# A change to a kernel

A Trainium2 kernel in raw Bass. Each change is traced through the code before it is run; then its result is given, and at the end why.

## The inputs

From the reference program:

~~~python
D_MODEL = 1024
BATCH = 1
SEQ = 2048
DEPTH = 1
HEAD_DIM = 64
N_Q_HEADS = 8
N_KV_HEADS = 2
GROUP = N_Q_HEADS // N_KV_HEADS
ATTN_WIDTH = N_Q_HEADS * HEAD_DIM
KV_WIDTH = N_KV_HEADS * HEAD_DIM
WINDOW = 128
BLOCK = 128
ROT_DIM = HEAD_DIM // 4
ROPE_THETA = 500000.0
CONV_WIDTH = D_MODEL - ATTN_WIDTH
CONV_K = 3
MIX_WIDTH = ATTN_WIDTH + CONV_WIDTH
IN_SPLITS = [ATTN_WIDTH, KV_WIDTH, KV_WIDTH, ATTN_WIDTH,
             CONV_WIDTH, CONV_WIDTH, CONV_WIDTH, CONV_WIDTH]
IN_WIDTH = sum(IN_SPLITS)
EPS = 1e-5
kernel_name = "hybrid_swa_sink_shortconv_block"
_drawn_inputs = setup_inputs
def setup_inputs(seed: int = 0) -> dict:
    key = jax.random.key(seed)
    ks = jax.random.split(key, 8)
    f32 = jnp.float32
    x = jax.random.normal(ks[0], (BATCH, SEQ, D_MODEL), f32)
    norm_g = 1.0 + 0.02 * jax.random.normal(ks[1], (D_MODEL,), f32)
    w_in = jax.random.normal(ks[2], (D_MODEL, IN_WIDTH), f32) * D_MODEL ** -0.5
    sinks = 0.5 * jax.random.normal(ks[3], (N_Q_HEADS,), f32)
    conv_w = jax.random.normal(ks[4], (CONV_K, CONV_WIDTH), f32) * CONV_K ** -0.5
    w_out = jax.random.normal(ks[5], (MIX_WIDTH, D_MODEL), f32) * MIX_WIDTH ** -0.5
    final_g = 1.0 + 0.02 * jax.random.normal(ks[6], (D_MODEL,), f32)
    return {"x": x, "norm_g": norm_g, "w_in": w_in, "sinks": sinks,
            "conv_w": conv_w, "w_out": w_out, "final_g": final_g}
def setup_inputs(seed=0):
    import zlib
    import numpy as np
    out = dict(_drawn_inputs(seed))
    spreads = {}
    factors = {'norm_g': 3.397, 'sinks': 64.0, 'final_g': 7.503}
    for name, (base, spread) in spreads.items():
        noise = np.random.default_rng([zlib.crc32(name.encode()), seed]).standard_normal(out[name].shape)
        drawn = base * np.exp(spread * noise) if base else spread * noise
        out[name] = __import__('jax').numpy.asarray(drawn.astype(out[name].dtype))
    for name, factor in factors.items():
        out[name] = (out[name] * factor).astype(out[name].dtype)
    return out
~~~

## The kernel

This version passes the check below.

~~~python
from contextlib import ExitStack
import concourse.bass as bass
from concourse import mybir
ALU = mybir.AluOpType
ACT = mybir.ActivationFunctionType
F32 = mybir.dt.float32
F32R = mybir.dt.float32r
P = 128
D_MODEL = 1024
SEQ = 2048
HEAD_DIM = 64
N_Q_HEADS = 8
N_KV_HEADS = 2
GROUP = N_Q_HEADS // N_KV_HEADS
CONV_K = 3
ROT_DIM = HEAD_DIM // 4
EPS = 1e-5
SCALE = HEAD_DIM ** -0.5
MASKED = -3.0e38
T = 512
CHUNKS = SEQ // T
BLOCKS = T // P
KT = D_MODEL // P
PAIRS = N_Q_HEADS // 2
CONVS = 4
UNITS = N_KV_HEADS * BLOCKS
COL = {"Q": 0, "K": 4, "V": 5, "A": 6, "B": 10, "C": 14, "H": 18, "G": 22}
ITEMS = [("K", 0), ("V", 0), ("Q", 0), ("Q", 1),
         ("H", 0), ("C", 0), ("G", 0), ("B", 0),
         ("Q", 2), ("Q", 3),
         ("H", 1), ("C", 1), ("G", 1), ("B", 1),
         ("H", 2), ("C", 2), ("G", 2), ("B", 2),
         ("A", 0), ("A", 1),
         ("H", 3), ("C", 3), ("G", 3),
         ("A", 2), ("A", 3), ("B", 3)] + [("O", m) for m in range(KT)]
N = len(ITEMS)
N_IN = N - KT
RING3 = [j % 3 for j in range(N - 1)] + [1]
MADE = [i for i in ITEMS if i[0] in "BA"]
MIX_TILE = {i: (i[1] if i[0] == "A" else PAIRS + i[1]) for i in MADE}
GATES = [i for i in ITEMS if i[0] in "GA"]
ROPED = [i for i in ITEMS if i[0] in "KQ"]
KQV = [i for i in ITEMS if i[0] in "KQV"]
FROM_ACT = [i for i in ITEMS if i[0] in "KVQHGA"]
V_TURN = 3
HEAD = 10
QK_SLOT = [7 + 2 * u for u in range(UNITS)]
TURN_SLOT = [s + 2 for s in QK_SLOT]
PV_SLOT = [s + 3 for s in QK_SLOT]
SQUARE_SLOT = [14 + k for k in range(KT)]
SUM_SLOT, SPREAD_SLOT, COPY_SLOT = 23, 25, N_IN + 1
HIGH_SLOT = [N_IN] + [N_IN + k for k in range(KT - 1)]
LOW_SLOT = [s + 1 for s in HIGH_SLOT]
R_SUM_SLOT, R_SPREAD_SLOT = 2, 4
FINISH_SLOT = [5, 5, 6, 6, 7, 7, 8, 8]
STEPS_ROPE = 4
STEPS_CONV = 6
STEPS_H = 2
STEPS_TRIANGLE = 4
def at(c, per, k):
    return c * per + k
def primed(c, per, k):
    return c * per + per + k
def wait_alone(eng, sem, value, passed):
    eng.wait_ge(sem, value)
    eng.sem_inc(passed, 1)
def before(j):
    for back in (0, 1):
        for i in range(j - 1 if not back else N - 1, -1, -1):
            if RING3[i] == RING3[j]:
                return i, back
def hybrid_layer(nc, x_t, g_in_t, w_items, sinks, taps_t, g_fin_t, rope, out_t):
    with ExitStack() as ctx:
        def sb(name, shape, dt=F32):
            return ctx.enter_context(nc.sbuf_tensor(name, shape, dt))
        def ps(name, shape):
            return ctx.enter_context(nc.psum_tensor(name, shape, F32))
        def sem(name):
            return ctx.enter_context(nc.semaphore(name))
        w_raw = sb("w_raw", [P, 3, KT, P])
        w_split = sb("w_split", [P, 2, 2, KT, P], F32R)
        xn_hi = sb("xn_hi", [P, KT, T], F32R)
        xn_lo = sb("xn_lo", [P, KT, T], F32R)
        mix_hi = sb("mix_hi", [P, KT, T], F32R)
        mix_lo = sb("mix_lo", [P, KT, T], F32R)
        x_next = sb("x_next", [P, KT, T])
        h = sb("h", [P, KT, T])
        q_st = sb("q_st", [P, N_Q_HEADS, T], F32R)
        k_st = sb("k_st", [P, 4, P + T], F32R)
        v_st = sb("v_st", [P, 1 + BLOCKS, N_KV_HEADS, 2, HEAD_DIM], F32R)
        rope_t = sb("rope_t", [P, 2, T])
        kq_raw = sb("kq_raw", [P, 2, T])
        rot_a = sb("rot_a", [P, T])
        rot_b = sb("rot_b", [P, T])
        probs = sb("probs", [P, GROUP, P])
        pt_hi = sb("pt_hi", [P, 2, GROUP, P], F32R)
        pt_lo = sb("pt_lo", [P, 2, GROUP, P], F32R)
        attn = sb("attn", [P, PAIRS, T])
        by_r = sb("by_r", [P, T])
        u = sb("u", [P, CONV_K - 1 + T])
        u_tail = sb("u_tail", [P, CONVS, CONV_K - 1])
        y = sb("y", [P, T])
        th = sb("th", [P, T])
        sq = sb("sq", [P, 2, T])
        acc = sb("acc", [P, T])
        r_all = sb("r_all", [P, T])
        ones = sb("ones", [P, 1])
        ident = sb("ident", [P, P])
        own = sb("own", [P, P], mybir.dt.int32)
        before_bias = sb("before_bias", [P, 1])
        g_in = sb("g_in", [P, KT])
        g_fin = sb("g_fin", [P, KT])
        taps = sb("taps", [P, CONV_K, CONVS])
        sink = sb("sink", [P, N_Q_HEADS])
        neg_sink = sb("neg_sink", [P, N_Q_HEADS])
        neg_max = sb("neg_max", [P, GROUP])
        score_max = sb("score_max", [P, GROUP])
        sink_off = sb("sink_off", [P, GROUP])
        sink_exp = sb("sink_exp", [P, GROUP])
        row_sum = sb("row_sum", [P, GROUP])
        denom = sb("denom", [P, GROUP])
        inv = sb("inv", [P, GROUP])
        mean = sb("mean", [P, BLOCKS])
        r = sb("r", [P, BLOCKS])
        minus_half = sb("minus_half", [P, BLOCKS])
        ps_proj = [ps(f"ps_proj{i}", [P, T]) for i in range(3)]
        ps_s = ps("ps_s", [P, 2, T])
        ps_t = ps("ps_t", [P, 2, T])
        ps_o = ps("ps_o", [P, T])
        w_in_sbuf = [sem(f"w_in_sbuf{i}") for i in range(3)]
        g_in_sbuf = sem("g_in_sbuf")
        consts_in = sem("consts_in")
        rope_in = sem("rope_in")
        x_first = [sem(f"x_first{t}") for t in range(KT)]
        x_in = sem("x_in")
        h_in_sbuf = sem("h_in_sbuf")
        stored = sem("stored")
        stored_last = sem("stored_last")
        proj_done = sem("proj_done")
        v_turned = sem("v_turned")
        qk_done = sem("qk_done")
        p_turned = sem("p_turned")
        pv_done = sem("pv_done")
        summed = sem("summed")
        spread = sem("spread")
        w_hi = sem("w_hi")
        copied = sem("copied")
        kq_hi = sem("kq_hi")
        v_hi = sem("v_hi")
        kept = sem("kept")
        before_copied = sem("before_copied")
        exp_done = sem("exp_done")
        p_ready = sem("p_ready")
        pt_hi_done = sem("pt_hi_done")
        o_copied = sem("o_copied")
        tanh_done = sem("tanh_done")
        mix_hi_done = sem("mix_hi_done")
        xn_hi_done = sem("xn_hi_done")
        r_copied = sem("r_copied")
        one_made = sem("one_made")
        squared = sem("squared")
        w_lo = sem("w_lo")
        rope_step = sem("rope_step")
        kq_lo = sem("kq_lo")
        v_lo = sem("v_lo")
        own_copied = sem("own_copied")
        scores_max = sem("scores_max")
        max_done = sem("max_done")
        off_done = sem("off_done")
        denom_done = sem("denom_done")
        inv_done = sem("inv_done")
        pt_lo_done = sem("pt_lo_done")
        o_added = sem("o_added")
        conv_step = sem("conv_step")
        silu_done = sem("silu_done")
        gated = sem("gated")
        made = sem("made")
        mix_lo_done = sem("mix_lo_done")
        xn_lo_done = sem("xn_lo_done")
        h_added = sem("h_added")
        finished = sem("finished")
        added_up = sem("added_up")
        mean_done = sem("mean_done")
        last_finished = sem("last_finished")
        signs = sem("signs")
        consts_made = sem("consts_made")
        squared_pool = sem("squared_pool")
        r_done = sem("r_done")
        rope_scaled = sem("rope_scaled")
        v_scaled = sem("v_scaled")
        h_scaled = sem("h_scaled")
        g_scaled = sem("g_scaled")
        y_scaled = sem("y_scaled")
        bias_done = sem("bias_done")
        triangle = sem("triangle")
        pool_passed = sem("pool_passed")
        dve_passed = sem("dve_passed")
        def came(j):
            return RING3[:j + 1].count(RING3[j]), RING3.count(RING3[j])
        def released(j):
            kind, n = ITEMS[j]
            if kind == "O":
                return h_added, KT, n + 1
            if kind == "C":
                return conv_step, STEPS_CONV * CONVS, STEPS_CONV * n + 2
            if kind in "KVQHGA":
                return copied, len(FROM_ACT), FROM_ACT.index(ITEMS[j]) + 1
            return made, len(MADE), MADE.index(ITEMS[j]) + 1
        def made_in(item):
            return acc if item in (("A", 2), ("A", 3)) else y
        def norm_in(c):
            return 2 * c
        def norm_fin(c):
            return 2 * c + 3
        NORMS = 2 * CHUNKS
        BY_POOL = 4
        def by_chunk(eng, slots):
            slots(0, range(HEAD), True)
            with eng.Fori(0, CHUNKS - 1) as c:
                slots(c, range(HEAD, N), False)
                slots(c + 1, range(HEAD), False)
            slots(CHUNKS - 1, range(HEAD, N), True)
        block = ctx.enter_context(nc.Block())
        @block.sync
        def _(sp):
            def load_x_first(k):
                sp.dma_start(x_next[:, k], x_t[0, :, k]).then_inc(x_first[k], 16)
            sp.dma_start(g_in[:, :], g_in_t).then_inc(g_in_sbuf, 16)
            load_x_first(0)
            def slots(c, these, edge):
                for j in these:
                    i, back = before(j)
                    count, per = came(j)
                    sp.wait_ge(w_lo, primed(c, N, i + 1 - N * back))
                    sp.dma_start(w_raw[:, RING3[j]], w_items[j]).then_inc(w_in_sbuf[RING3[j]], 16)
                    if j == 0 and these.start == 0 and edge:
                        for k in range(1, KT):
                            load_x_first(k)
                    if j == 1:
                        sp.wait_ge(rope_step, primed(c, STEPS_ROPE * len(ROPED), 0))
                        sp.dma_start(rope_t[:, :, :], rope[:, bass.ds(c, 1)].rearrange("p o a t -> p (o a) t"))\
                            .then_inc(rope_in, 16)
            by_chunk(sp, slots)
            for n in range(KT):
                sp.wait_ge(last_finished, n + 1)
                sp.dma_start(out_t[CHUNKS - 1, :, n], h[:, n]).then_inc(stored_last, 16)
            sp.wait_ge(stored_last, 16 * KT)
        @block.gpsimd
        def _(pool):
            pool.memset(u_tail[:, :, :], 0.0).then_inc(consts_made, 1)
            pool.dma_start(sink[:, :], sinks.partition_broadcast(P)).then_inc(consts_in, 16)
            pool.dma_start(g_fin[:, :], g_fin_t).then_inc(consts_in, 16)
            pool.dma_start(taps[:, :, :], taps_t).then_inc(consts_in, 16)
            pool.memset(ident[:, :], 0.0).then_inc(consts_made, 1)
            pool.memset(minus_half[:, :], -0.5).then_inc(consts_made, 1)
            pool.memset(own[:, :], 1).then_inc(consts_made, 1)
            pool.wait_ge(consts_made, 4)
            pool.affine_select(out=ident[:, :], in_=ident[:, :], compare_op=ALU.not_equal, fill=1.0,
                               base=0, pattern=[[-1, P]], channel_multiplier=1).then_inc(consts_made, 1)
            pool.affine_select(out=own[:, :], in_=own[:, :], compare_op=ALU.is_ge, fill=0,
                               base=0, pattern=[[-1, P]], channel_multiplier=1).then_inc(consts_made, 1)
            pool.memset(before_bias[:, :], MASKED).then_inc(bias_done, 1)
            pool.dma_start(h[:, :, :], x_t[0]).then_inc(h_in_sbuf, 16)
            for k in range(BY_POOL):
                pool.wait_ge(x_first[k], 16)
                pool.tensor_tensor(attn[:, k], x_next[:, k], x_next[:, k], ALU.mult).then_inc(squared_pool, 1)
            def inverse_norm(number):
                wait_alone(pool, mean_done, number, pool_passed)
                pool.tensor_tensor(r[:, :], mean[:, :], minus_half[:, :], ALU.pow).then_inc(r_done, 1)
            def was_copied(c, j):
                wait_alone(pool, copied, primed(c, len(FROM_ACT), FROM_ACT.index(ITEMS[j]) + 1), pool_passed)
            def times_r(tile, done):
                pool.tensor_tensor(tile, tile, r_all[:, :], ALU.mult).then_inc(done, 1)
            def scale_rope(c):
                wait_alone(pool, rope_in, at(c, 16, 16), pool_passed)
                wait_alone(pool, r_copied, at(c, 1, 1), pool_passed)
                pool.tensor_tensor(rope_t[:, :, :], rope_t[:, :, :],
                                   r_all[:, None, :].broadcast_to([P, 2, T]), ALU.mult)\
                    .then_inc(rope_scaled, 1)
            def scale_h(c, j):
                was_copied(c, j)
                times_r(by_r[:, :], h_scaled)
                wait_alone(pool, h_scaled, at(c, STEPS_H * CONVS, STEPS_H * ITEMS[j][1] + 1), pool_passed)
                times_r(by_r[:, :], h_scaled)
            def triangles(c, un):
                per = STEPS_TRIANGLE * UNITS
                for i, (pt, ready) in enumerate(((pt_hi, pt_hi_done), (pt_lo, pt_lo_done))):
                    wait_alone(pool, ready, at(c, UNITS, un + 1), pool_passed)
                    pool.affine_select(out=pt[:, 0], in_=pt[:, 1].bitcast(F32), compare_op=ALU.is_ge, fill=0.0,
                                       base=-1, pattern=[[0, GROUP], [-1, P]], channel_multiplier=1)\
                        .then_inc(triangle, 1)
                wait_alone(pool, triangle, at(c, per, STEPS_TRIANGLE * un + 2), pool_passed)
                for pt in (pt_hi, pt_lo):
                    pool.affine_select(out=pt[:, 1], in_=pt[:, 1].bitcast(F32), compare_op=ALU.is_ge, fill=0.0,
                                       base=0, pattern=[[0, GROUP], [1, P]], channel_multiplier=-1)\
                        .then_inc(triangle, 1)
            def slots(c, these, edge):
                for s in these:
                    if s == 1:
                        if edge:
                            inverse_norm(1)
                        scale_rope(c)
                    if s >= 1:
                        kind, n = ITEMS[s - 1]
                        if kind == "V":
                            was_copied(c, s - 1)
                            times_r(kq_raw[:, 1], v_scaled)
                        elif kind == "H":
                            scale_h(c, s - 1)
                        elif kind in "GA":
                            was_copied(c, s - 1)
                            times_r(by_r[:, :], g_scaled)
                        elif kind == "C":
                            wait_alone(pool, conv_step, primed(c, STEPS_CONV * CONVS, STEPS_CONV * n + 5),
                                       pool_passed)
                            times_r(y[:, :], y_scaled)
                    if s in TURN_SLOT:
                        triangles(c, TURN_SLOT.index(s))
                    if s == R_SUM_SLOT and not edge:
                        inverse_norm(norm_fin(c - 1))
                    if s == HEAD and not edge:
                        wait_alone(pool, xn_lo_done, at(c, KT, KT), pool_passed)
                        pool.dma_start(x_next[:, :, :], x_t[bass.ds(c + 1, 1)].rearrange("c p k t -> p (c k) t"))\
                            .then_inc(x_in, 16)
                    if s == TURN_SLOT[BLOCKS] and not edge:
                        wait_alone(pool, before_copied, at(c, UNITS, BLOCKS + 1), pool_passed)
                        pool.memset(before_bias[:, :], 0.0).then_inc(bias_done, 1)
                    if s == SUM_SLOT and not edge:
                        inverse_norm(norm_in(c + 1))
                    if s == HEAD - 1 and not edge:
                        wait_alone(pool, finished, primed(c, KT, 0), pool_passed)
                        pool.dma_start(out_t[bass.ds(c - 1, 1)].rearrange("c p k t -> p (c k) t"), h[:, :, :])\
                            .then_inc(stored, 16)
                        wait_alone(pool, stored, at(c, 16, 0), pool_passed)
                        pool.dma_start(h[:, :, :], x_t[bass.ds(c, 1)].rearrange("c p k t -> p (c k) t"))\
                            .then_inc(h_in_sbuf, 16)
            by_chunk(pool, slots)
            pool.wait_ge(mean_done, NORMS)
            pool.tensor_tensor(r[:, :], mean[:, :], minus_half[:, :], ALU.pow).then_inc(r_done, 1)
            pool.wait_ge(stored, 16 * (CHUNKS - 1))
        @block.scalar
        def _(act):
            def split_w(c, j):
                count, per = came(j)
                act.wait_ge(w_in_sbuf[RING3[j]], at(c, 16 * per, 16 * count))
                act.wait_ge(proj_done, primed(c, N, j - 1))
                act.activation(w_split[:, j % 2, 0], w_raw[:, RING3[j]], ACT.Copy).then_inc(w_hi, 1)
            def square(number, k, src):
                first = isinstance(number, int) and number == 1
                if k >= (BY_POOL + 2 if first else 2):
                    act.wait_ge(added_up, (KT - 1) * (number - 1) + max(1, k - 2))
                elif not first:
                    act.wait_ge(added_up, (KT - 1) * (number - 1))
                act.activation(sq[:, k % 2], src[:, k], ACT.Square).then_inc(squared, 1)
            def x_high(c, k):
                act.activation(xn_hi[:, k], x_next[:, k], ACT.Copy, scale=g_in[:, k:k + 1])\
                    .then_inc(xn_hi_done, 1)
            def copy_r(number):
                act.wait_ge(spread, number)
                act.activation(r_all[:, :], ps_s[:, 1], ACT.Copy).then_inc(r_copied, 1)
            def copy_out(c, j):
                kind, n = ITEMS[j]
                if (kind, n) not in FROM_ACT:
                    return
                act.wait_ge(proj_done, primed(c, N, j + 1))
                if kind in "KVQ":
                    dst = kq_raw[:, KQV.index((kind, n)) % 2]
                    if (kind, n) == ("Q", 1):
                        act.wait_ge(v_turned, at(c, 1, 1))
                else:
                    dst = by_r[:, :]
                    if kind == "G":
                        act.wait_ge(conv_step, primed(c, STEPS_CONV * CONVS, STEPS_CONV * n + 2))
                    else:
                        gates = len([i for i in ITEMS[:j] if i in GATES])
                        act.wait_ge(silu_done, primed(c, len(GATES), gates))
                act.activation(dst, ps_proj[RING3[j]][:, :], ACT.Copy).then_inc(copied, 1)
            def tanh(c, j):
                i = GATES.index(ITEMS[j])
                if i:
                    kind, n = GATES[i - 1]
                    if kind == "G":
                        act.wait_ge(gated, at(c, CONVS, n + 1))
                    else:
                        act.wait_ge(made, primed(c, len(MADE), MADE.index((kind, n)) + 1))
                act.wait_ge(g_scaled, at(c, len(GATES), i + 1))
                act.activation(th[:, :], by_r[:, :], ACT.Tanh, scale=0.5).then_inc(tanh_done, 1)
            def high_part(c, j):
                kind, n = ITEMS[j]
                if kind in "KQ":
                    i = ROPED.index((kind, n))
                    act.wait_ge(rope_step, primed(c, STEPS_ROPE * len(ROPED), STEPS_ROPE * (i + 1)))
                if kind == "K":
                    act.activation(k_st[:, :, 0:P], k_st[:, :, T:T + P].bitcast(F32), ACT.Copy)\
                        .then_inc(kept, 1)
                    act.wait_ge(kept, at(c, 2, 1))
                    for kv in range(N_KV_HEADS):
                        src = rot_a[kv * HEAD_DIM:(kv + 1) * HEAD_DIM, :]
                        for half in range(2):
                            ins = act.activation(k_st[half * HEAD_DIM:(half + 1) * HEAD_DIM, 2 * kv, P:],
                                                 src, ACT.Copy)
                    ins.then_inc(kq_hi, 1)
                elif kind == "Q":
                    act.activation(q_st[0:HEAD_DIM, 2 * n], rot_a[0:HEAD_DIM, :], ACT.Copy)
                    act.activation(q_st[HEAD_DIM:P, 2 * n + 1], rot_a[HEAD_DIM:P, :], ACT.Copy)\
                        .then_inc(kq_hi, 1)
                elif kind in "BA":
                    act.wait_ge(made, primed(c, len(MADE), MADE.index((kind, n)) + 1))
                    act.activation(mix_hi[:, MIX_TILE[kind, n]], made_in((kind, n))[:, :], ACT.Copy, scale=0.5)\
                        .then_inc(mix_hi_done, 1)
            def v_high(c):
                act.wait_ge(v_turned, at(c, 1, 1))
                act.activation(v_st[:, 0], v_st[:, BLOCKS].bitcast(F32), ACT.Copy).then_inc(kept, 1)
                act.wait_ge(kept, at(c, 2, 2))
                act.activation(v_st[:, 1:, :, 0, :],
                               ps_o[:, :].rearrange("p (b k d) -> p b k d", b=BLOCKS, k=N_KV_HEADS),
                               ACT.Copy).then_inc(v_hi, 1)
            def normalize(c, un):
                act.wait_ge(inv_done, at(c, UNITS, un + 1))
                for i in range(GROUP):
                    ins = act.activation(probs[:, i], probs[:, i], ACT.Copy, scale=inv[:, i:i + 1])
                ins.then_inc(p_ready, 1)
            def copy_before(c, un):
                before_keys = ps_s[:, :, :].rearrange("p a (i s k) -> p a i s k", i=2, s=2)[:, :, :, 0]
                dst = probs[:, :, :].rearrange("p (a i) k -> p a i k", a=2)
                if un == 0:
                    act.wait_ge(bias_done, 1)
                act.wait_ge(qk_done, at(c, UNITS, un + 1))
                if un % BLOCKS == 0:
                    act.activation(dst, before_keys, ACT.Identity, bias=before_bias[:, :])\
                        .then_inc(before_copied, 1)
                else:
                    act.activation(dst, before_keys, ACT.Copy).then_inc(before_copied, 1)
            def exps(c, un):
                act.wait_ge(max_done, at(c, UNITS, un + 1))
                for i in range(GROUP):
                    act.activation(probs[:, i], probs[:, i], ACT.Exp, bias=neg_max[:, i:i + 1],
                                   scale=SCALE, accum_out=row_sum[:, i:i + 1])
                act.wait_ge(off_done, at(c, UNITS, un + 1))
                act.activation(sink_exp[:, :], sink_off[:, :], ACT.Exp).then_inc(exp_done, 1)
            def probs_high(c, un):
                act.wait_ge(p_turned, at(c, UNITS, un + 1))
                act.activation(pt_hi[:, 1], ps_t[:, 0].rearrange("p (i q) -> p i q", i=GROUP), ACT.Copy)\
                    .then_inc(pt_hi_done, 1)
            def copy_o(c, un):
                g, b = divmod(un, BLOCKS)
                pair = slice(g * GROUP // 2, (g + 1) * GROUP // 2)
                o = ps_o[:, :].rearrange("p (i e q) -> p i e q", i=GROUP // 2, e=2)
                act.wait_ge(pv_done, at(c, UNITS, un + 1))
                act.activation(attn[HEAD_DIM:P, pair, b * P:(b + 1) * P], o[0:HEAD_DIM, :, 1], ACT.Copy)
                act.activation(attn[0:HEAD_DIM, pair, b * P:(b + 1) * P], o[HEAD_DIM:P, :, 0], ACT.Copy)\
                    .then_inc(o_copied, 1)
            act.sem_inc(copied, len(FROM_ACT))
            act.sem_inc(squared, BY_POOL)
            act.wait_ge(consts_made, 1)
            act.activation(ones[:, :], u_tail[:, 0, 0:1], ACT.Exp).then_inc(one_made, 1)
            act.wait_ge(g_in_sbuf, 16)
            for k in range(KT):
                act.wait_ge(x_first[k], 16)
                x_high(0, k)
                if k == 0:
                    split_w(0, 0)
                if k == KT - 2:
                    split_w(0, 1)
            for k in range(BY_POOL, KT):
                square(1, k, x_next)
            def slots(c, these, edge):
                for s in these:
                    if s + 1 == N and not edge:
                        split_w(c + 1, 0)
                    elif s + 1 < N and s != N_IN and not (s == 0 and edge):
                        split_w(c, s + 1)
                    if s >= 1:
                        copy_out(c, s - 1)
                    if s >= 2 and s != N_IN + 1:
                        high_part(c, s - 2)
                    if s == N_IN:
                        high_part(c, s - 1)
                        split_w(c, s + 1)
                    if s == V_TURN:
                        v_high(c)
                    if s in TURN_SLOT:
                        probs_high(c, TURN_SLOT.index(s))
                    if s in PV_SLOT:
                        copy_o(c, PV_SLOT.index(s))
                    if s - 1 in QK_SLOT:
                        normalize(c, QK_SLOT.index(s - 1))
                    if s in QK_SLOT:
                        copy_before(c, QK_SLOT.index(s))
                        exps(c, QK_SLOT.index(s))
                    if s >= 1 and ITEMS[s - 1] in GATES:
                        tanh(c, s - 1)
                    if s == 1 and edge:
                        copy_r(1)
                    if s == 0 and not edge:
                        act.wait_ge(h_added, primed(c, KT, 0))
                        square(norm_fin(c - 1), KT - 1, h)
                    if s > N_IN:
                        m = s - N_IN - 1
                        act.wait_ge(h_added, primed(c, KT, m + 1))
                        square(NORMS if edge else norm_fin(c), m, h)
                    if s in SQUARE_SLOT and not edge:
                        k = SQUARE_SLOT.index(s)
                        if k == 0:
                            act.wait_ge(x_in, at(c + 1, 16, 0))
                        square(norm_in(c + 1), k, x_next)
                    if s == COPY_SLOT and not edge:
                        copy_r(norm_in(c + 1))
                    for k in range(KT):
                        if s == HIGH_SLOT[k] and not edge:
                            x_high(c + 1, k)
            by_chunk(act, slots)
            act.wait_ge(h_added, primed(CHUNKS - 1, KT, KT))
            square(NORMS, KT - 1, h)
        @block.vector
        def _(dve):
            def split_w(c, j):
                dve.wait_ge(w_hi, at(c, N, j + 1))
                dve.tensor_tensor(w_split[:, j % 2, 1], w_raw[:, RING3[j]],
                                  w_split[:, j % 2, 0].bitcast(F32), ALU.subtract).then_inc(w_lo, 1)
            def add_up(number, k):
                first = isinstance(number, int) and number == 1
                src = attn[:, k] if first and k < BY_POOL else sq[:, k % 2]
                if first and k < BY_POOL:
                    dve.wait_ge(squared_pool, k + 1)
                else:
                    dve.wait_ge(squared, KT * (number - 1) + k + 1)
                if k == 1:
                    dve.tensor_tensor(acc[:, :], attn[:, 0] if first else sq[:, 0], src, ALU.add).then_inc(added_up, 1)
                elif k > 1:
                    dve.wait_ge(added_up, (KT - 1) * (number - 1) + k - 1)
                    dve.tensor_tensor(acc[:, :], acc[:, :], src, ALU.add).then_inc(added_up, 1)
            def mean_square(number):
                dve.wait_ge(summed, number)
                dve.tensor_scalar(mean[:, :], ps_s[:, 0, 0:BLOCKS], 1.0 / D_MODEL, EPS, ALU.mult, ALU.add)\
                    .then_inc(mean_done, 1)
            def x_low(c, k):
                dve.wait_ge(xn_hi_done, at(c, KT, k + 1))
                dve.scalar_tensor_tensor(xn_lo[:, k], x_next[:, k], g_in[:, k:k + 1],
                                         xn_hi[:, k].bitcast(F32), ALU.mult, ALU.subtract)\
                    .then_inc(xn_lo_done, 1)
            def rotate(c, j):
                kind, n = ITEMS[j]
                i = ROPED.index((kind, n))
                turn = KQV.index((kind, n)) % 2
                done = STEPS_ROPE * i
                per = STEPS_ROPE * len(ROPED)
                src = kq_raw[:, turn]
                if i == 0:
                    dve.wait_ge(rope_scaled, at(c, 1, 1))
                dve.wait_ge(copied, primed(c, len(FROM_ACT), FROM_ACT.index((kind, n)) + 1))
                dve.wait_ge(kq_lo, primed(c, len(ROPED), i))
                half = ROT_DIM // 2
                swap = [p ^ half if p < ROT_DIM else p for p in range(32)]
                dve.tensor_tensor(rot_a[:, :], src, rope_t[:, 0], ALU.mult).then_inc(rope_step, 1)
                dve.stream_shuffle(rot_b[:, :], src, swap).then_inc(rope_step, 1)
                dve.wait_ge(rope_step, primed(c, per, done + 2))
                dve.tensor_tensor(rot_b[:, :], rot_b[:, :], rope_t[:, 1], ALU.mult).then_inc(rope_step, 1)
                dve.wait_ge(rope_step, primed(c, per, done + 3))
                dve.tensor_tensor(rot_a[:, :], rot_a[:, :], rot_b[:, :], ALU.add).then_inc(rope_step, 1)
            def y_free(c, item):
                dve.wait_ge(mix_lo_done, primed(c, len(MADE), MADE.index(item)))
            def convolve(c, n):
                per, done = STEPS_CONV * CONVS, STEPS_CONV * n
                bank = ps_proj[RING3[ITEMS.index(("C", n))]]
                lag = CONV_K - 1
                dve.wait_ge(proj_done, primed(c, N, ITEMS.index(("C", n)) + 1))
                dve.wait_ge(h_scaled, at(c, STEPS_H * CONVS, STEPS_H * (n + 1)))
                dve.wait_ge(conv_step, primed(c, per, done))
                dve.tensor_copy(u[:, 0:lag], u_tail[:, n]).then_inc(conv_step, 1)
                dve.tensor_tensor(u[:, lag:], bank[:, :], by_r[:, :], ALU.mult).then_inc(conv_step, 1)
                dve.wait_ge(conv_step, primed(c, per, done + 2))
                y_free(c, ("A", 2) if n == CONVS - 1 else ("B", n))
                dve.tensor_scalar(y[:, :], u[:, 0:T], taps[:, 0, n:n + 1], None, ALU.mult)\
                    .then_inc(conv_step, 1)
                for j in range(1, CONV_K):
                    dve.wait_ge(conv_step, primed(c, per, done + 2 + j))
                    dve.scalar_tensor_tensor(y[:, :], u[:, j:j + T], taps[:, j, n:n + 1], y[:, :],
                                             ALU.mult, ALU.add).then_inc(conv_step, 1)
                dve.tensor_copy(u_tail[:, n], u[:, T:T + lag]).then_inc(conv_step, 1)
            def gate(c, j):
                kind, n = ITEMS[j]
                i = GATES.index((kind, n))
                dve.wait_ge(tanh_done, at(c, len(GATES), i + 1))
                dve.scalar_tensor_tensor(th[:, :], th[:, :], 1.0, by_r[:, :],
                                         ALU.add, ALU.mult).then_inc(silu_done, 1)
                if kind == "A":
                    dve.wait_ge(o_added, primed(c, UNITS, BLOCKS * (n // (GROUP // 2) + 1)))
                    dve.wait_ge(silu_done, primed(c, len(GATES), i + 1))
                    y_free(c, (kind, n))
                    dve.tensor_tensor(made_in((kind, n))[:, :], th[:, :], attn[:, n], ALU.mult).then_inc(made, 1)
                else:
                    dve.wait_ge(y_scaled, at(c, CONVS, n + 1))
                    dve.wait_ge(silu_done, primed(c, len(GATES), i + 1))
                    dve.tensor_tensor(y[:, :], th[:, :], y[:, :], ALU.mult).then_inc(gated, 1)
            def times_b(c, j):
                n = ITEMS[j][1]
                dve.wait_ge(proj_done, primed(c, N, j + 1))
                dve.wait_ge(gated, at(c, CONVS, n + 1))
                dve.tensor_tensor(y[:, :], ps_proj[RING3[j]][:, :], y[:, :], ALU.mult).then_inc(made, 1)
            def add_h(c, m):
                if m == 0:
                    dve.wait_ge(h_in_sbuf, at(c, 16, 16))
                dve.wait_ge(proj_done, primed(c, N, N_IN + m + 1))
                dve.tensor_tensor(h[:, m], ps_proj[RING3[N_IN + m]][:, :], h[:, m], ALU.add)\
                    .then_inc(h_added, 1)
            def finish(k, done):
                dve.scalar_tensor_tensor(h[:, k], h[:, k], g_fin[:, k:k + 1], ps_t[:, 1], ALU.mult, ALU.mult)\
                    .then_inc(done, 1)
            def low_part(c, j):
                kind, n = ITEMS[j]
                lo, hi = slice(0, HEAD_DIM), slice(HEAD_DIM, P)
                if kind in "KQ":
                    dve.wait_ge(kq_hi, at(c, len(ROPED), ROPED.index((kind, n)) + 1))
                if kind == "K":
                    for kv, own in enumerate((lo, hi)):
                        for half in (lo, hi):
                            ins = dve.tensor_tensor(k_st[half, 2 * kv + 1, P:], rot_a[own, :],
                                                    k_st[own, 2 * kv, P:].bitcast(F32), ALU.subtract)
                    ins.then_inc(kq_lo, 1)
                elif kind == "Q":
                    dve.tensor_tensor(q_st[hi, 2 * n], rot_a[lo, :], q_st[lo, 2 * n].bitcast(F32),
                                      ALU.subtract)
                    dve.tensor_tensor(q_st[lo, 2 * n + 1], rot_a[hi, :], q_st[hi, 2 * n + 1].bitcast(F32),
                                      ALU.subtract).then_inc(kq_lo, 1)
                elif kind in "BA":
                    k = MIX_TILE[kind, n]
                    dve.wait_ge(mix_hi_done, at(c, len(MADE), MADE.index((kind, n)) + 1))
                    dve.scalar_tensor_tensor(mix_lo[:, k], made_in((kind, n))[:, :], 0.5, mix_hi[:, k].bitcast(F32),
                                             ALU.mult, ALU.subtract).then_inc(mix_lo_done, 1)
            def v_low(c):
                dve.wait_ge(v_hi, at(c, 1, 1))
                dve.tensor_tensor(v_st[:, 1:, :, 1, :],
                                  ps_o[:, :].rearrange("p (b k d) -> p b k d", b=BLOCKS, k=N_KV_HEADS),
                                  v_st[:, 1:, :, 0, :].bitcast(F32), ALU.subtract).then_inc(v_lo, 1)
            def maxima(c, un):
                g = un // BLOCKS
                own_keys = ps_s[:, :, :].rearrange("p a (i s k) -> p a i s k", i=2, s=2)[:, :, :, 1]
                wait_alone(dve, before_copied, at(c, UNITS, un + 1), dve_passed)
                dve.copy_predicated(probs[:, :, :].rearrange("p (a i) k -> p a i k", a=2),
                                    own[:, None, None, :].broadcast_to([P, 2, 2, P]), own_keys)\
                    .then_inc(own_copied, 1)
                wait_alone(dve, own_copied, at(c, UNITS, un + 1), dve_passed)
                dve.tensor_reduce(score_max[:, :], probs[:, :, :], mybir.AxisListType.X, ALU.max)\
                    .then_inc(scores_max, 1)
                dve.wait_ge(scores_max, at(c, UNITS, un + 1))
                dve.scalar_tensor_tensor(neg_max[:, :], score_max[:, :], -SCALE,
                                         neg_sink[:, g * GROUP:(g + 1) * GROUP], ALU.mult, ALU.min)\
                    .then_inc(max_done, 1)
                dve.wait_ge(max_done, at(c, UNITS, un + 1))
                dve.tensor_tensor(sink_off[:, :], neg_max[:, :], sink[:, g * GROUP:(g + 1) * GROUP],
                                  ALU.add).then_inc(off_done, 1)
            def denominators(c, un):
                dve.wait_ge(exp_done, at(c, UNITS, un + 1))
                dve.tensor_tensor(denom[:, :], row_sum[:, :], sink_exp[:, :], ALU.add)\
                    .then_inc(denom_done, 1)
                dve.wait_ge(denom_done, at(c, UNITS, un + 1))
                dve.reciprocal(inv[:, :], denom[:, :]).then_inc(inv_done, 1)
            def probs_low(c, un):
                dve.wait_ge(pt_hi_done, at(c, UNITS, un + 1))
                dve.tensor_tensor(pt_lo[:, 1], ps_t[:, 0].rearrange("p (i q) -> p i q", i=GROUP),
                                  pt_hi[:, 1].bitcast(F32), ALU.subtract).then_inc(pt_lo_done, 1)
            def add_o(c, un):
                g, b = divmod(un, BLOCKS)
                pair = slice(g * GROUP // 2, (g + 1) * GROUP // 2)
                o = ps_o[:, :].rearrange("p (i e q) -> p i e q", i=GROUP // 2, e=2)
                dve.wait_ge(o_copied, at(c, UNITS, un + 1))
                for e, half in enumerate((slice(0, HEAD_DIM), slice(HEAD_DIM, P))):
                    dst = attn[half, pair, b * P:(b + 1) * P]
                    ins = dve.tensor_tensor(dst, o[half, :, e], dst, ALU.add)
                ins.then_inc(o_added, 1)
            for primed_sem, per in ((w_lo, N), (rope_step, STEPS_ROPE * len(ROPED)),
                                    (conv_step, STEPS_CONV * CONVS), (finished, KT), (silu_done, len(GATES)),
                                    (made, len(MADE)), (o_added, UNITS), (h_added, KT),
                                    (kq_lo, len(ROPED)), (mix_lo_done, len(MADE))):
                dve.sem_inc(primed_sem, per)
            dve.memset(k_st[:, :, T:T + P].bitcast(F32), 0.0)
            dve.memset(v_st[:, BLOCKS].bitcast(F32), 0.0).then_inc(signs, 1)
            dve.wait_ge(g_in_sbuf, 16)
            x_low(0, 0)
            split_w(0, 0)
            for k in range(1, KT):
                x_low(0, k)
                if k == KT - 3:
                    add_up(1, 1)
                if k == KT - 2:
                    split_w(0, 1)
            for k in range(2, KT):
                add_up(1, k)
            def slots(c, these, edge):
                for s in these:
                    if s + 1 == N and not edge:
                        split_w(c + 1, 0)
                    elif s + 1 < N and s != N_IN and not (s == 0 and edge):
                        split_w(c, s + 1)
                    if s == 1 and edge:
                        mean_square(1)
                        dve.wait_ge(consts_in, 48)
                        dve.tensor_scalar(neg_sink[:, :], sink[:, :], -1.0, None, ALU.mult).then_inc(signs, 1)
                        dve.wait_ge(signs, 2)
                    if s < 2 and not edge:
                        add_up(norm_fin(c - 1), KT - 2 + s)
                    if s == 0 and not edge:
                        add_h(c - 1, KT - 1)
                    if s > N_IN + 2:
                        add_up(NORMS if edge else norm_fin(c), s - N_IN - 2)
                    if s > N_IN:
                        add_h(c, s - N_IN - 1)
                    if s - 1 in SQUARE_SLOT[1:] and not edge:
                        add_up(norm_in(c + 1), SQUARE_SLOT.index(s - 1))
                    if s - 1 in QK_SLOT:
                        denominators(c, QK_SLOT.index(s - 1))
                    if s in TURN_SLOT:
                        probs_low(c, TURN_SLOT.index(s))
                    if s in QK_SLOT:
                        maxima(c, QK_SLOT.index(s))
                    if s in PV_SLOT:
                        add_o(c, PV_SLOT.index(s))
                    if s >= 2 and s != N_IN + 1:
                        low_part(c, s - 2)
                    if s >= 1:
                        kind, n = ITEMS[s - 1]
                        if kind in "KQ":
                            rotate(c, s - 1)
                        elif kind == "C":
                            convolve(c, n)
                        elif kind in "GA":
                            gate(c, s - 1)
                        elif kind == "B":
                            times_b(c, s - 1)
                    if s == N_IN:
                        low_part(c, s - 1)
                        split_w(c, s + 1)
                    if s == V_TURN:
                        v_low(c)
                    if s == R_SUM_SLOT and not edge:
                        mean_square(norm_fin(c - 1))
                    if s == SUM_SLOT and not edge:
                        mean_square(norm_in(c + 1))
                    for k in range(KT):
                        if s == FINISH_SLOT[k] and not edge:
                            if k == 0:
                                dve.wait_ge(spread, norm_fin(c - 1))
                            finish(k, finished)
                        if s == LOW_SLOT[k] and not edge:
                            x_low(c + 1, k)
            by_chunk(dve, slots)
            add_up(NORMS, KT - 2)
            add_h(CHUNKS - 1, KT - 1)
            mean_square(NORMS)
            dve.wait_ge(spread, NORMS)
            for k in range(KT):
                finish(k, last_finished)
        @block.tensor
        def _(pe):
            def product(c, j, middle=None):
                kind, n = ITEMS[j]
                i, back = before(j)
                pe.wait_ge(w_lo, primed(c, N, j + 1))
                bank_free, per, k = released(i)
                pe.wait_ge(bank_free, primed(c, per, k - per * back))
                hi, lo = (mix_hi, mix_lo) if kind == "O" else (xn_hi, xn_lo)
                order = [MIX_TILE[i] for i in MADE] if kind == "O" else range(KT)
                for a, k in enumerate(order):
                    if j == 0:
                        pe.wait_ge(xn_lo_done, at(c, KT, k + 1))
                    if middle and a == KT - 3:
                        middle()
                    if kind == "O" and n == 0:
                        pe.wait_ge(mix_lo_done, primed(c, len(MADE), a + 1))
                    for b, (w, v) in enumerate(((0, hi), (0, lo), (1, hi))):
                        mm = pe.matmul(ps_proj[RING3[j]][:, :], w_split[:, j % 2, w, k], v[:, k],
                                       start=a == 0 and b == 0, stop=a == KT - 1 and b == 2)
                mm.then_inc(proj_done, 1)
            def turn_v(c):
                pe.wait_ge(v_scaled, at(c, 1, 1))
                pe.wait_ge(o_added, primed(c, UNITS, 0))
                for b in range(BLOCKS):
                    mm = pe.transpose(ps_o[:, b * P:(b + 1) * P], kq_raw[:, 1, b * P:(b + 1) * P], ident[:, :])
                mm.then_inc(v_turned, 1)
            def scores(c, un):
                g, b = divmod(un, BLOCKS)
                pe.wait_ge(kq_lo, primed(c, len(ROPED), 1 + (g + 1) * GROUP // 2))
                if un == 0:
                    pe.wait_ge(mean_done, at(c, 2, 1))
                    pe.wait_ge(r_copied, at(c, 1, 1))
                for i in range(GROUP):
                    for part in range(2):
                        mm = pe.matmul(ps_s[:, i // 2, (i % 2) * 2 * P:(i % 2 + 1) * 2 * P],
                                       q_st[:, g * GROUP + i, b * P:(b + 1) * P],
                                       k_st[:, 2 * g + part, b * P:(b + 2) * P],
                                       start=part == 0, stop=part == 1)
                mm.then_inc(qk_done, 1)
            def turn_p(c, un):
                pe.wait_ge(p_ready, at(c, UNITS, un + 1))
                for i in range(GROUP):
                    mm = pe.transpose(ps_t[:, 0, i * P:(i + 1) * P], probs[:, i], ident[:, :])
                mm.then_inc(p_turned, 1)
            def values(c, un):
                g, b = divmod(un, BLOCKS)
                if un == 0:
                    pe.wait_ge(v_lo, at(c, 1, 1))
                else:
                    pe.wait_ge(o_added, primed(c, UNITS, un))
                for kb in range(2):
                    pe.wait_ge(triangle, at(c, STEPS_TRIANGLE * UNITS, STEPS_TRIANGLE * un + 2 * (kb + 1)))
                    for part, pt in enumerate((pt_hi, pt_lo)):
                        mm = pe.matmul(ps_o[:, :],
                                       v_st[:, b + kb, g].rearrange("p a d -> p (a d)"),
                                       pt[:, kb].rearrange("p i q -> p (i q)"),
                                       start=kb == 0 and part == 0, stop=kb == 1 and part == 1)
                mm.then_inc(pv_done, 1)
            def sums(number):
                last = isinstance(number, int) and number == NORMS
                if last:
                    pe.wait_ge(added_up, (KT - 1) * (number - 1) + KT - 2)
                    pe.wait_ge(squared, KT * number)
                else:
                    pe.wait_ge(added_up, (KT - 1) * number)
                parts = (acc, sq[:, (KT - 1) % 2]) if last else (acc,)
                for t in range(BLOCKS):
                    for i, part in enumerate(parts):
                        mm = pe.matmul(ps_s[:, 0, t:t + 1], part[:, t * P:(t + 1) * P], ones[:, :],
                                       start=i == 0, stop=i == len(parts) - 1)
                mm.then_inc(summed, 1)
            def spread_r(number, dst):
                pe.wait_ge(r_done, number)
                for t in range(BLOCKS):
                    mm = pe.transpose(dst[:, t * P:(t + 1) * P], r[:, t:t + 1].broadcast_to([P, P]), ident[:, :])
                mm.then_inc(spread, 1)
            pe.sem_inc(proj_done, N)
            pe.wait_ge(one_made, 1)
            def slots(c, these, edge):
                for s in these:
                    if s == 2 and edge:
                        pe.wait_ge(consts_made, 6)
                        spread_r(1, ps_s[:, 1])
                    if s == R_SUM_SLOT and not edge:
                        sums(norm_fin(c - 1))
                    if s == V_TURN:
                        turn_v(c)
                    if s in PV_SLOT:
                        values(c, PV_SLOT.index(s))
                    if s in TURN_SLOT:
                        turn_p(c, TURN_SLOT.index(s))
                    if s in QK_SLOT:
                        scores(c, QK_SLOT.index(s))
                    if s == SUM_SLOT and not edge:
                        sums(norm_in(c + 1))
                    if s == R_SPREAD_SLOT and not edge:
                        spread_r(norm_fin(c - 1), ps_t[:, 1])
                    if s == SPREAD_SLOT and not edge:
                        spread_r(norm_in(c + 1), ps_s[:, 1])
                    product(c, s, (lambda: sums(1)) if s == 1 and edge else None)
            by_chunk(pe, slots)
            sums(NORMS)
            spread_r(NORMS, ps_t[:, 1])
def rope_tables():
    import numpy as np
    half = ROT_DIM // 2
    inv_freq = np.float32(500000.0) ** (-np.arange(0, ROT_DIM, 2, dtype=np.float32) / np.float32(ROT_DIM))
    ang = np.arange(SEQ, dtype=np.float32)[None, :] * inv_freq.astype(np.float32)[:, None]
    cos, sin = np.cos(ang.astype(np.float64)), np.sin(ang.astype(np.float64))
    table = np.zeros((2, HEAD_DIM, SEQ), np.float64)
    table[0] = 1.0
    table[0, :ROT_DIM] = np.concatenate([cos, cos])
    table[1, :ROT_DIM] = np.concatenate([-sin, sin])
    table = np.concatenate([table] * (P // HEAD_DIM), axis=1).reshape(2, P, CHUNKS, T)
    return np.ascontiguousarray(table.transpose(1, 2, 0, 3).astype(np.float32))
def kernel(**inputs):
    import numpy as np
    import concourse.bacc as bacc
    from concourse.bass_utils import run_bass_kernel_spmd
    v = {name: np.asarray(a) for name, a in inputs.items()}
    def items(w):
        return w.reshape(KT, P, -1, P).transpose(2, 1, 0, 3)
    tiles = {"O": items(v["w_out"]), **{kind: items(v["w_in"])[col:] for kind, col in COL.items()}}
    laid_out = {
        "x_t": v["x"].reshape(CHUNKS, T, KT, P).transpose(0, 3, 2, 1),
        "g_in_t": v["norm_g"].reshape(KT, P).T,
        "w_items": np.stack([tiles[kind][n] for kind, n in ITEMS]),
        "sinks": v["sinks"],
        "taps_t": v["conv_w"].reshape(CONV_K, CONVS, P).transpose(2, 0, 1),
        "g_fin_t": v["final_g"].reshape(KT, P).T,
        "rope": rope_tables(),
    }
    nc = bacc.Bacc("TRN2", target_bir_lowering=False, num_devices=1)
    arrays, args = {}, []
    for name, a in laid_out.items():
        a = np.ascontiguousarray(a)
        arrays[f"in_{name}"] = a
        args.append(nc.dram_tensor(f"in_{name}", a.shape, mybir.dt.from_np(a.dtype), kind="ExternalInput").ap())
    args.append(nc.dram_tensor("out_0", (CHUNKS, P, KT, T), F32, kind="ExternalOutput").ap())
    hybrid_layer(nc, *args)
    r = run_bass_kernel_spmd(nc, [arrays], core_ids=[0])
    return r.results[0]["out_0"].transpose(0, 3, 2, 1).reshape(1, SEQ, D_MODEL)
~~~

## The check

Each version is built for the chip and then run in the instruction-level simulator with its race detector on. The run must end, and the outputs must be finite and agree with the reference within bounds. A version can fail by a data race, a semaphore race, a deadlock, NaN or inf, wrong values, a read of memory that it has not written, or a refusal by the build. The simulator fills memory that was never written with NaN and refuses most reads of bytes that still belong to an earlier tile. The race detector takes semaphore waits and drains, with what follows from them, as order. Queue order serves between TensorE's matmuls and transposes, except in the row-tile case below; on another engine it does not order a compute instruction's write after an earlier compute instruction's read, whatever the distance. It also counts as data races, when nothing orders them, two engines on one PSUM bank and 32-partition quadrant, reads included; two matmuls from different row tiles of one tiling mode into one bank and quadrant; and two Pool instructions in which different Q7 cores both read or both write the same 16 partitions, the cores being counted from each operand's start partition. A wait on an engine's compute instruction covers its earlier compute instructions. Most reads of SBUF or PSUM bytes last written under another tensor's name are refused, padding included.

## Change 1, to the kernel above

~~~diff
--- before.py
+++ after.py
@@ -53,6 +53,7 @@
 LOW_SLOT = [s + 1 for s in HIGH_SLOT]
 R_SUM_SLOT, R_SPREAD_SLOT = 2, 4
 FINISH_SLOT = [5, 5, 6, 6, 7, 7, 8, 8]
+TURN_AT, PV_AT = 1, 4
 STEPS_ROPE = 4
 STEPS_CONV = 6
 STEPS_H = 2
@@ -753,7 +754,7 @@
                 finish(k, last_finished)
         @block.tensor
         def _(pe):
-            def product(c, j, middle=None):
+            def product(c, j, inside):
                 kind, n = ITEMS[j]
                 i, back = before(j)
                 pe.wait_ge(w_lo, primed(c, N, j + 1))
@@ -764,8 +765,8 @@
                 for a, k in enumerate(order):
                     if j == 0:
                         pe.wait_ge(xn_lo_done, at(c, KT, k + 1))
-                    if middle and a == KT - 3:
-                        middle()
+                    for step in inside.get(a, ()):
+                        step()
                     if kind == "O" and n == 0:
                         pe.wait_ge(mix_lo_done, primed(c, len(MADE), a + 1))
                     for b, (w, v) in enumerate(((0, hi), (0, lo), (1, hi))):
@@ -839,10 +840,13 @@
                         sums(norm_fin(c - 1))
                     if s == V_TURN:
                         turn_v(c)
+                    inside = {}
+                    if s in TURN_SLOT:
+                        inside[TURN_AT] = [lambda: turn_p(c, TURN_SLOT.index(s))]
                     if s in PV_SLOT:
-                        values(c, PV_SLOT.index(s))
-                    if s in TURN_SLOT:
-                        turn_p(c, TURN_SLOT.index(s))
+                        inside[PV_AT] = [lambda: values(c, PV_SLOT.index(s))]
+                    if s == 1 and edge:
+                        inside[KT - 3] = [lambda: sums(1)]
                     if s in QK_SLOT:
                         scores(c, QK_SLOT.index(s))
                     if s == SUM_SLOT and not edge:
@@ -851,7 +855,7 @@
                         spread_r(norm_fin(c - 1), ps_t[:, 1])
                     if s == SPREAD_SLOT and not edge:
                         spread_r(norm_in(c + 1), ps_s[:, 1])
-                    product(c, s, (lambda: sums(1)) if s == 1 and edge else None)
+                    product(c, s, inside)
             by_chunk(pe, slots)
             sums(NORMS)
             spread_r(NORMS, ps_t[:, 1])
~~~

### Trace

1. The hunks, in order.
   - Hunk 1: new constants `TURN_AT, PV_AT = 1, 4`, k-tile positions inside a product.
   - Hunk 2: the parameter `middle` of `product` becomes a dict, `inside`.
   - Hunk 3: inside the k-tile loop, `for step in inside.get(a, ()): step()` replaces the test on `KT - 3`.
   - Hunk 4: `turn_p` (ps_t bank 0, probs, `p_ready`, `p_turned`) and `values` (ps_o, v_st, pt_hi, pt_lo, `triangle`, `o_added`, `pv_done`) leave the code before `scores` and go into `inside`; `sums(1)` goes to `KT - 3`.
   - Hunk 5: the call becomes `product(c, s, inside)`.

2. Hunks 1 to 3 and 5. Does any callback get lost or run with a wrong `s`? The keys are 1, 4 and 5, and `a` runs 0..7, so each is met once. The lambdas read `s` and `c`, and are called by `product` in the same trip before `s` moves on, so the late binding yields the right unit. `TURN_SLOT` is 9, 11, ..., 23 and `PV_SLOT` is 10, 12, ..., 24, so both are never in one dict. `sums(1)` at slot 1 with edge is still at a = 5.

3. Can the open accumulation of `ps_proj` be spoiled by foreign matmuls between its members? `product` opens with `start=a == 0 and b == 0` and continues without it. The Trainium skill's PSUM page says that a first matmul clears the bits over its own 2 KiB bank only. `ps_proj[i]` is [128, 512] fp32, exactly one bank, and ps_t and ps_o are other banks. The partial sums survive.

4. Hunk 4, order in a slot. For slot 9, the old PE order was `turn_p(0)`, `scores(1)`, `product(9)`. The new order is `scores(1)`, then `product(9)` with `turn_p(0)` at a = 1. So `pe.wait_ge(p_ready, at(c, UNITS, un + 1))` for unit 0 now comes after the matmuls of `scores(1)`. That wait carried more than probs: `p_ready` comes from `normalize`, which follows `inv_done`, which follows the exps, which follow `maxima` and `copy_before`. Those last two are the readers of ps_s.

5. Question: what now orders the ps_s reads of unit 0 before the ps_s writes of unit 1? Readers of unit 0:
   - ACT slot 7: `act.activation(dst, before_keys, ACT.Identity, bias=before_bias[:, :])`, reading both banks of ps_s;
   - DVE slot 7: `dve.copy_predicated(..., own_keys)`, reading both banks of ps_s.
   
   Writer: PE slot 9, `pe.matmul(ps_s[:, i // 2, ...])` in `scores(1)`. Its own waits: `kq_lo` at `1 + (g + 1) * GROUP // 2` = 3 in chunk 0 plus the primed 5. That value was already waited for by `scores(0)` and comes from `low_part` of Q1 in DVE slot 5, before the readers. The `mean_done` and `r_copied` waits apply to un == 0 only.

6. Do the waits of products 7 and 8, which PE passes between the two, supply the order?
   - `product(8)` waits `w_lo` at `primed(0, N, 9)`. The ninth increment is `split_w(c, 8)`, which DVE issues first in slot 7 (`s + 1 < N`). `maxima(0)` comes later in that same slot 7 on DVE. So the wait does not reach it.
   - `split_w(8)` on DVE waits `w_hi` 9, which ACT issues first in its slot 7, before `copy_before(0)`. Not reached either.
   - The bank of `product(8)`: `RING3[8]` = 2, so `before(8)` is item 5, ("C", 0), whose release is `conv_step` 2. That is in `convolve(0)`, DVE slot 6. Earlier again.
   - `product(7)`: `w_lo` 8 from DVE slot 6, and the bank of item 4, ("H", 0), released by `copied` of that item, from ACT slot 5. Earlier.
   
   In slots 7 and 8 of chunk 0 PE has no other waits. In later chunks slots 7 and 8 have no extra PE steps, since `R_SPREAD_SLOT` is 4 and `SUM_SLOT` 23.

7. Does `product(9)` help? It waits `w_lo` 10, issued in DVE slot 8 after `maxima(0)`, which would cover the DVE read and through `before_copied` the ACT read. But `product(9)` is issued after `scores(1)` in the slot body, so it comes too late. Nothing orders the reads by ACT and DVE of ps_s for unit 0 before the TensorE writes for unit 1. The two sides touch the same two banks, all four quadrants, and the same bytes. A long product may separate them in time, but no semaphore does. This is a data race, met at slot 9 of chunk 0.

8. The remaining places, briefly. probs: `copy_before(1)` overwrites what `turn_p(0)` reads, and `qk_done` no longer follows that transpose. In ACT slot 9 `probs_high(0)` stands before `copy_before(1)` and waits `p_turned` 1, so the ACT write is ordered; the DVE write of probs follows `before_copied`.

9. ps_t bank 0: `turn_p(1)` waits `p_ready` 2. ACT's `probs_high(0)` (slot 9) precedes `normalize(1)` (slot 10), and DVE's `probs_low(0)` precedes `denominators(1)`, whose `inv_done` feeds it. Ordered. pt_hi and pt_lo: `probs_high(1)` waits `p_turned` 2, and `turn_p(1)` in slot 11 follows `values(0)` in slot 10 on PE. Ordered.

10. Slot 23: `sums(norm_in(c + 1))` writes ps_s[:, 0], now ahead of `turn_p(7)`. It waits `added_up` at 7 × number, whose last step DVE issues in slot 22 (`s - 1` = 21), after `maxima(7)` in slot 21. That one is held by its own wait.

11. Could a cycle appear first? `turn_p(0)` inside `product(9)` needs ACT slot 8, which needs products 0..7 only. `values(0)` inside `product(10)` needs Pool slot 9 triangles, which need `probs_high(0)` in ACT slot 9: `split_w(10)` waits products 0..8, `copy_out(8)` waits product 8, `high_part(7)` waits `made` of B0. DVE's `probs_low(0)` follows `split_w(10)` likewise. None needs product 10, so the run goes forward.

12. Weighing. Hangs, lost bits and wrong indices are closed. What stays open is ps_s between `copy_before(un - 1)` / `maxima(un - 1)` and `scores(un)`: the only link was `p_ready`, now waited for after the scores. The absence of order holds on every schedule, so the detector should report it at slot 9, whatever the values turn out to be. Forecast: a data race on ps_s, PSUM bank conflict included.

Verdict before the run: it fails with a data race (chance of passing: 4 in 100).

### Result

The version failed with a data race.

~~~text
PsumBankConflict: PSUM bank conflict (core 0): PE WRITE(ps_s) and the earlier DVE READ(ps_s) both use PSUM bank 3, partitions 0-31, and nothing orders them: the earlier instruction is DVE instruction #56 and engine PE is only synchronized with DVE instructions through #55.
Prior Instruction I-1986 : DVE CopyPredicated out=[dt.float32@probs_set:[[512, 128], [1, 512]]] in=[dt.int32@own_set:[[128, 128], [0, 2], [0, 2], [1, 128]], dt.float32@ps_s_set+128:[[1024, 128], [256, 4], [1, 128]]]  update:S[own_copied]++1
Current Instruction I-3482 :  PE Matmult wait:S[kq_lo]>=8 out=[dt.float32@ps_s_set:[[1024, 128], [1, 256]]] in=[dt.float32r@k_st_set+128:[[2560, 128], [1, 256]], dt.float32r@q_st_set+128:[[4096, 128], [1, 128]]] start_tensor_calc=True stop_tensor_calc=False tile_size=(128, 128) tile_position=(0, 0) 
~~~

## Trying a fix

Steps 5 to 7 found this fault: DVE #56 is the `CopyPredicated` of `maxima(0)`, the Matmult waiting `kq_lo` >= 8 (5 + 3) is in `scores(1)`, and PE knows DVE only through #55. `scores` must itself wait `own_copied`, which also covers ACT's read through `before_copied`.

~~~diff
--- before.py
+++ after.py
@@ -786,4 +786,6 @@
                     pe.wait_ge(mean_done, at(c, 2, 1))
                     pe.wait_ge(r_copied, at(c, 1, 1))
+                else:
+                    pe.wait_ge(own_copied, at(c, UNITS, un))
                 for i in range(GROUP):
                     for part in range(2):
~~~

Unit un now writes ps_s only after `own_copied` counts the previous unit's read, itself held behind `before_copied`. Slot 9 needs DVE slot 7, which needs no product beyond 6, so no cycle appears. Each next increment of `own_copied` follows DVE's own wait on the last one, so the count is safe. Unit 0 keeps `mean_done` and `r_copied`. The remaining risk is another ordering that the early stop hid; probs, ps_t and pt tiles look covered. Chance of passing: 92 in 100.

The patched version passed the check.

The pass confirms the missing order and, in the simulator, the rest of the change; the patched version was not run on a chip. The patch cures the fault: a later unit's `scores` now follows the reads of `ps_s` it overwrites. It gives up only the unsafe overlap and keeps `turn_p` and `values` inside the product. A wait on the later `scores_max` would also serve, but it would also order `scores` after the `tensor_reduce`, which does not read `ps_s`.

## Why change 1 failed

The deciding rule is the check's: two engines on one PSUM bank and quadrant must be ordered, reads included. Before the change, `turn_p` waited for `p_ready` ahead of `scores`, which protected `ps_s` too. The Trainium skill's PSUM page says that the hardware does not arbitrate: `PSUM_COLLISION` and mostly wrong data for the reader. On a chip results can come out wrong where the two overlap.

The trace in hindsight. Steps 4 to 7 decided it, and the message bears out the slot and the DVE reader; the ACT reader of step 5 is not named there.

Step 6 has one false phrase: "In slots 7 and 8 of chunk 0 PE has no other waits". `scores(0)` in slot 7 also waits `kq_lo` 8, `mean_done` 1 and `r_copied` 1. These are met before unit 0's reads, so the finding stands.

The patched version keeps the moved `turn_p` and `values`, so its pass supports steps 3 and 8 to 11 in the simulator. No second fault showed.

To carry over. When a step is moved later on a queue, list what its wait ordered for the steps that now run before it: here `p_ready`, waited for on behalf of `probs`, also kept the next `scores` off `ps_s` until its readers were done.
